# A change to a kernel

A Trainium2 kernel in raw Bass. Each change is traced through the code before it is run; then its result is given, and at the end why.

## The inputs

From the reference program:

~~~python
D_MODEL = 1024
BATCH = 1
SEQ = 256
DEPTH = 2
N_MIXERS = 4
D_FF = 2816
NORM_EPS = 1e-6
GN_EPS = 1e-5
ROPE_THETA = 10000.0
Q_BLOCK = 128
NEG_INF = -1e30
A_HEADS = 16
A_HEAD_DIM = 64
A_PATTERNS = ((128, 1), (512, 4), (2048, 16))
A_GROUPS = len(A_PATTERNS)
A_WIDTH = A_GROUPS * A_HEADS * A_HEAD_DIM
B_HEADS = 16
B_NOPE = 64
B_ROPE = 32
B_QK = B_NOPE + B_ROPE
B_VDIM = 64
B_Q_RANK = 384
B_KV_RANK = 256
C_HEADS = 8
C_KDIM = 128
C_VDIM = 256
C_CHUNK = 128
D_WIDTH = 1024
D_BLOCKS = 4
D_BLOCK = D_WIDTH // D_BLOCKS
D_CONV = 4
LRU_C = 8.0
f32 = jnp.float32
CTX_LEN = 256
GRID_W = 64
MLP_HIDDEN = 4 * D_MODEL
N_MOD = 6
NEG_INF_2 = -1e30
ATTN_HEADS = 16
ATTN_KV_HEADS = 4
ATTN_GROUP = ATTN_HEADS // ATTN_KV_HEADS
HEAD_DIM = D_MODEL // ATTN_HEADS
WINDOW = 128
ATTN_BLOCK = 128
ROPE_BASE = 10000.0
ROPE_AXIS_DIM = HEAD_DIM // 2
ROPE_FREQS = ROPE_AXIS_DIM // 2
GLA_HEADS = 4
GLA_KEY_DIM = D_MODEL // 2
GLA_VAL_DIM = D_MODEL
GLA_DK = GLA_KEY_DIM // GLA_HEADS
def setup_inputs(seed=0):
    out = dict(first_inputs(seed))
    for name, value in second_inputs(seed + 1).items():
        if name != "x":
            out[name + "_2"] = value
    return out
def setup_inputs(seed=0):
    import zlib
    import numpy as np
    out = dict(_drawn_inputs(seed))
    spreads = {}
    factors = {'a_q_gain': 5.801,
     'a_k_gain': 6.342,
     'b_q_a_gain': 6.968,
     'b_kv_a_gain': 3.906,
     'b_q_gain': 7.056,
     'b_k_gain': 6.516,
     'g_pre_mix_2': 5.454,
     'g_post_mix_2': 28.539,
     'g_pre_mlp_2': 23.847,
     'g_post_mlp_2': 31.843,
     'attn_sink_2': 8.0,
     'gla_gate_bias_2': 4.216,
     'gla_g_norm_2': 56.04}
    for name, (base, spread) in spreads.items():
        noise = np.random.default_rng([zlib.crc32(name.encode()), seed]).standard_normal(out[name].shape)
        drawn = base * np.exp(spread * noise) if base else spread * noise
        out[name] = jnp.asarray(drawn.astype(out[name].dtype))
    for name, factor in factors.items():
        out[name] = (out[name] * factor).astype(out[name].dtype)
    return out
~~~

## The kernel

This version passes the check below. Parts that the changes do not touch are left out, as marked.

~~~python
import math
import numpy as np
import concourse.bass as bass
import concourse.mybir as mybir
from concourse.alu_op_type import AluOpType as ALU
F32 = mybir.dt.float32
F32R = mybir.dt.float32r
I32 = mybir.dt.int32
ACT = mybir.ActivationFunctionType
AX = mybir.AxisListType.X
D = 1024
KT = 8
# ... lines 13 to 24 left out
MASK_A = 0
# ... lines 26 to 28 left out
AX_S = 1792
SEL = 1920
# ... lines 31 to 37 stand in the diff
    for tb in range(2):
        t = tb * 128 + p
        n = 128 * (tb + 1)
        s = np.arange(n)[None, :]
# ... lines 42 to 49 stand in the diff
        c[:, MASK_C + tb * 512 + 256:MASK_C + tb * 512 + 512] = np.where(np.abs(t - s) <= 128, 0.0, NEG)
    c[:, IDENT:IDENT + 128] = np.eye(128)
    inv = (np.float32(10000.0) ** (-np.arange(16, dtype=np.float32) * np.float32(2.0) / np.float32(32.0))).astype(np.float32)
    for tb in range(2):
# ... lines 54 to 66 left out
    for at, half in ((0, 32), (32, 16)):
# ... lines 68 to 71 left out
    same = (j // 64) == (i // 64)
    tri = np.concatenate([same & (j <= i), same & (j >= i)], 1).astype(np.int32)
    return c, freq, tri
class Signal:
    def __init__(self, handle, step=1):
        self.handle, self.step, self.n, self.at = handle, step, 0, {}
        self.fresh = set()
    def up(self, key):
        assert key not in self.fresh, key
        self.fresh.add(key)
        self.n += self.step
        self.at[key] = self.n
        return self.handle, self.step
    def name(self, key):
        self.at[key] = self.n
class Idle:
    def then_inc(self, handle, step):
        return self
# ... lines 90 to 96 left out
    def wait_ge(self, signal, key):
        if self.counting:
            return
        value = signal.at[key]
        if self.past.get(signal, 0) < value:
            self.past[signal] = value
            self.e.wait_ge(signal.handle, value)
# ... lines 104 to 110 left out
class Program:
    def __init__(self, nc, A, out):
        self.nc, self.A, self.out = nc, A, out
# ... lines 114 to 117 left out
        self.lin, self.turned, self.summed, self.spread = s["lin"], s["turned"], s["summed"], s["spread"]
        self.scored, self.weighed, self.modded, self.gla_mm = s["scored"], s["weighed"], s["modded"], s["gla_mm"]
        self.hi, self.r_act, self.xh, self.hh, self.silu = s["hi"], s["r_act"], s["xh"], s["hh"], s["silu"]
        self.sq_act, self.evac, self.expd, self.a_step, self.y_act = s["sq_act"], s["evac"], s["expd"], s["a_step"], s["y_act"]
        self.lo, self.r_dve, self.col, self.xl, self.mean = s["lo"], s["r_dve"], s["col"], s["xl"], s["mean"]
        self.diag, self.rstd_, self.gated_, self.prod, self.res = s["diag"], s["rstd"], s["gated"], s["prod"], s["res"]
        self.maxed, self.rotated, self.emptied, self.o_done = s["maxed"], s["rotated"], s["emptied"], s["o_done"]
        self.v_step, self.y_dve, self.mod = s["v_step"], s["y_dve"], s["mod"]
        self.ones, self.sq, self.powd, self.mul, self.hl = s["ones"], s["sq"], s["powd"], s["mul"], s["hl"]
        self.p_step, self.norm, self.res_pool = s["p_step"], s["norm"], s["res_pool"]
        self.ld_x, self.ld_ctx, self.ld_rows, self.ld_ident, self.ld_consts = (s[n] for n in LOADS[:5])
        self.ld_gains, self.ld_pos, self.ld_masks, self.ld_gate, self.store = s["ld_gains"], s["ld_pos"], s["ld_masks"], s["ld_gate"], s["store"]
# ... lines 130 to 143 left out
    def place(self):
        nc = self.nc
        at = (nc.sbuf_base + 63) // 64 * 64
# ... lines 147 to 170 left out
        self.tmp_at = at
        self.TMP = f("TMP", 4096)[:]
# ... lines 173 to 187 stand in the diff
        self.MR = f("MR", 512)[:]
        self.TR = self.small[:, 0:8]
# ... lines 190 to 197 left out
        self.PS = nc.alloc_psum_tensor("PS", [128, 8, 512], F32)
        I = self.CST
        self.ident = I[:, IDENT:IDENT + 128]
        self.phase_views()
    def phase_views(self):
        v, H, X0, X1 = self.view, self.h_at, self.x_at, self.x_at + 16384
        self.stage = [v(base, at, [128, 2048]).rearrange("p (b d) -> p b d", b=2) for base, at in ((X0, 2048), (H, 0))]
        self.rows = v(H, 2048, [128, 384]).rearrange("p (a b) -> p a b", a=3)
# ... lines 206 to 209 left out
        self.aQK = [[v(H, 3072 + 1536 * (2 * i + w), [128, 1536]).rearrange("p (g c) -> p g c", g=3) for w in range(2)] for i in range(2)]
        self.aSM = [v(H, 9216 + 768 * i, [128, 768]) for i in range(2)]
        self.aPT = [v(H, 10752 + 768 * i, [128, 768]) for i in range(2)]
# ... lines 213 to 238 left out
        two = lambda base, at: v(base, at, [128, 1024]).rearrange("p (e t) -> p e t", e=2)
# ... lines 240 to 260 left out
        self.ang_r, self.sn, self.hs = self.ang[:, 224:320], self.ang[:, 320:416], self.ang[:, 416:512]
    def tensor_program(self):
        self.stream, self.parted = [], []
        self.bank, self.bank_of = [[] for _ in range(8)], {}
# ... lines 265 to 323 left out
    def sync_program(self):
        self.start_sp()
        sp, masks = self.sp, {}
        at = [c for c, (src, nk, nn, tag) in enumerate(self.stream) if tag == "grid"][0]
# ... lines 328 to 335 left out
    def load_weights(self, c):
        src, nk, nn, tag = self.stream[c]
# ... lines 338 to 341 left out
    def pe_chunk(self, src, nk, nn, tag=""):
# ... lines 343 to 349 left out
    def act_begin(self, n=1, held=0):
        act = self.act
        for i in range(n):
            self.act_begun += 1
            while self.act_split < len(self.parted) and self.parted[self.act_split] < self.act_begun + AHEAD - (held if i + 1 == n else 0):
                q = self.act_split
                j = self.parted[q]
                _, nk, nn, _ = self.stream[j]
# ... lines 358 to 362 left out
    def dve_begin(self, n=1, held=0):
        dve = self.dve
        for i in range(n):
            self.dve_begun += 1
            while self.dve_split < len(self.parted) and self.parted[self.dve_split] < self.dve_begun + AHEAD - (held if i + 1 == n else 0):
                q = self.dve_split
                j = self.parted[q]
                _, nk, nn, _ = self.stream[j]
# ... lines 371 to 377 left out
    def empties(self, banks, *by):
        for b in banks:
            self.bank[b] = by
    def mm(self, out, l, r, start, stop, skip=False):
        return self.pe.e.matmul(out, l, r, start=start, stop=stop, skip_group_check=skip)
# ... lines 383 to 401 left out
    def pe_linear(self, src, x, b0, T, name, tag="", mid=None):
# ... lines 403 to 406 left out
        for k0 in range(0, nk_all, step):
            nk = min(step, nk_all - k0)
# ... lines 409 to 427 left out
    def pe_tokens(self, src, tag, h, b, at, name, wtag=""):
# ... lines 429 to 431 left out
        for tb in range(2):
# ... lines 433 to 444 left out
        for tb in range(2):
# ... lines 446 to 455 left out
        for tb in range(2):
# ... lines 457 to 462 left out
    def pe_spread(self, tag, h, b):
        pe = self.pe
        dg = self.std[:, 256 * h:256 * h + 256]
        for tb in range(2):
# ... lines 467 to 470 left out
            self.mm(self.PS[:, b, 256 + 128 * tb:384 + 128 * tb], self.ONES, dg[:, o], True, True).then_inc(*self.spread.up((tag, tb)))
    def dve_mean(self, tag, h, ps, summed):
        dve, T = self.dve, self.TR[:, 4 * h:4 * h + 4]
        dve.wait_ge(self.summed, summed)
        dve.e.tensor_scalar(T[:, 2:4], ps, 1.0 / D, EPS, ALU.mult, ALU.add).then_inc(*self.mean.up(tag))
# ... lines 476 to 482 left out
        for tb in range(2):
# ... lines 484 to 488 left out
    def pool_fold(self, SQ, key):
        pool = self.pool
        pool.e.tensor_tensor(SQ[:, 0:2], SQ[:, 0:2], SQ[:, 2:4], ALU.add).then_inc(*self.p_step.up(("fold", key)))
        pool.wait_ge(self.p_step, ("fold", key))
        pool.e.tensor_tensor(SQ[:, 0], SQ[:, 0], SQ[:, 1], ALU.add).then_inc(*self.sq.up(key))
    def tiles(self, t):
        return t.rearrange("p (k t) -> p k t", k=KT)
    def feed_act(self, tag, q, slot, at, ready, free):
# ... lines 497 to 502 left out
        for k in range(4 * q, 4 * q + 4):
            act.e.activation(self.XH[slot][:, k, :], R[:, k, :], ACT.Copy, scale=self.COL[:, at + k:at + k + 1]).then_inc(*self.xh.up((tag, k)))
# ... lines 505 to 524 left out
    def res_dve(self, tag, half, factor):
# ... lines 526 to 528 left out
        dve.e.scalar_tensor_tensor(r, self.PS[:, b0:b0 + 4, 0:256], factor, r, ALU.mult, ALU.add).then_inc(*self.res.up((tag, half)))
# ... lines 530 to 533 left out
    SIZES = [sum(r for _, _, r in group) for group in ROWS]
    def start_sp(self):
        sp, A = self.sp, self.A
        by_tokens = lambda a: a.rearrange("(b p) d -> p b d", p=128)
        sp.e.dma_start(self.CST[:, IDENT:CONST_W], A["const"][:, IDENT:CONST_W]).then_inc(*self.ld_ident.up("ident"))
        sp.e.dma_start(self.stage[1], by_tokens(A["x"][0])).then_inc(*self.ld_x.up("x"))
        for i, group in enumerate(self.ROWS):
            at = 0
            for n, pat, r in group:
                sp.e.dma_start(self.rows[at:at + r, i, :], A[n].rearrange(pat, p=128)).then_inc(*self.ld_rows.up(n))
                at += r
        self.ld_rows.name("rows")
        for c in range(FIRST):
# ... lines 547 to 557 stand in the diff
    def start_pool(self):
        pool = self.pool
# ... lines 560 to 564 left out
    def start_pe(self):
        pe = self.pe
        pe.wait_ge(self.ld_rows, "rows")
        pe.wait_ge(self.ld_ident, "ident")
        for i, n in enumerate(self.SIZES):
            self.tr(self.PS[:, 4 + i, 0:n], self.rows[0:n, i, :], n).then_inc(*self.turned.up(("rows", i)))
# ... lines 571 to 581 left out
    def residual_act(self, h):
        act = self.act
        for k2 in (0, 2):
            act.wait_ge(self.turned, ("residual", h, k2))
            act.e.activation(self.R[:, h, 2 * k2:2 * k2 + 2, :].rearrange("p k t -> p (k t)"), self.PS[:, k2, :], ACT.Copy).then_inc(*self.r_act.up((h, k2)))
# ... lines 587 to 595 left out
    def start_dve(self):
        dve, at = self.dve, 0
        for i, n in enumerate(self.SIZES):
            dve.wait_ge(self.turned, ("rows", i))
# ... lines 600 to 613 left out
        act.e.activation(self.hs, self.ang_r, ACT.Sin, scale=0.5).then_inc(*self.a_step.up("half"))
# ... lines 615 to 626 left out
        hs = self.ang[:, 416:512]
        cs = self.ang[:, 512:608].rearrange("p (b f) -> p b f", b=2)
        self.sn, self.hs, self.ang_r = self.ang[:, 320:416], hs, r
        def chain(key):
            dve.wait_ge(self.v_step, key)
        up = lambda key: self.v_step.up(key)
# ... lines 633 to 730 left out
        nxt, slot, at = self.FEEDS[s]
# ... lines 732 to 742 left out
                act.e.activation(self.tiles(self.TMP[:, 2048:4096])[:, 4 * half:4 * half + 4, :], self.R[:, 1, 4 * half:4 * half + 4, :], ACT.Square).then_inc(*self.sq_act.up(("grid", half)))
# ... lines 744 to 746 left out
        dve, tag, PS = self.dve, f"f{s}", self.PS
# ... lines 748 to 770 left out
        nxt, slot, at = self.FEEDS[s]
# ... lines 772 to 841 left out
    def modulation_pe(self):
        pe, PS = self.pe, self.PS
# ... lines 844 to 851 left out
        before = None
        for l in range(2):
            w = self.A["w_mod_2"][l]
            for n in range(12):
                for k0 in (0, 4):
                    c, wr, _ = self.pe_chunk(w[k0 * 128:k0 * 128 + 512, n * 512:n * 512 + 512], 4, 512, "mod")
# ... lines 858 to 868 left out
                before = (l, n)
# ... lines 870 to 893 left out
    def modulation_dve(self):
        dve = self.dve
        def turn(l, n, b2):
            bm = self.COL[:, 112 + 48 * l + 4 * n:116 + 48 * l + 4 * n].unsqueeze(2).to_broadcast([128, 4, 2])
            dve.wait_ge(self.modded, (l, n))
            dve.e.tensor_tensor(self.MOD[:, l, 4 * n:4 * n + 4, :], self.PS[:, b2, 0:8].rearrange("p (n s) -> p n s", s=2), bm, ALU.add).then_inc(*self.mod.up((l, n, "sum")))
            g = {1: (0, 48, 1.0), 2: (1, 64, 0.0), 4: (2, 80, 1.0), 5: (3, 96, 0.0)}.get(n // 2)
            if n % 2 and g:
# ... lines 902 to 904 left out
                dve.e.scalar_tensor_tensor(self.MA[:, l, a], self.MOD[:, l, 4 * n - 4:4 * n + 4, :], plus, col, ALU.add, ALU.mult).then_inc(*self.mod.up((l, n, "gain")))
            self.mod.name((l, n))
        b2 = yield
        before = None
        for l in range(2):
            for n in range(12):
# ... lines 911 to 914 left out
                before = (l, n)
# ... lines 916 to 929 left out
    def turn_o_act(self, tag, h):
        act = self.act
        for k2 in range(4):
            act.wait_ge(self.turned, (tag, "o", k2))
            act.e.activation(self.XH[h][:, 2 * k2:2 * k2 + 2, :].rearrange("p k t -> p (k t)"), self.PS[:, k2, :], ACT.Copy).then_inc(*self.xh.up((tag, 2 * k2)))
    def turn_o_dve(self, tag, h):
        dve = self.dve
        for k2 in range(4):
            o = slice(2 * k2, 2 * k2 + 2)
# ... lines 939 to 956 left out
            self.feed_dve(nxt, half, 0, at, [(self.res, (tag, half))], self.x_free(nxt))
    def attn_out_pool(self, tag, nxt):
# ... lines 959 to 969 stand in the diff
            b = i % 2
# ... lines 971 to 974 left out
                self.empties([7], (self.mean, "dil"))
# ... lines 976 to 982 stand in the diff
                for tb in range(2):
                    o = pair * 256 + tb * 128
                    m = self.tr(PS[:, b, o:o + 128], QR[kind][:, tb * 256 + pair * 128:tb * 256 + pair * 128 + 128])
# ... lines 986 to 1015 stand in the diff
                    m = self.tr(PS[:, b, i * 128:i * 128 + 128], self.aSM[u][:, (c0 + i) * 128:(c0 + i) * 128 + 128])
                m.then_inc(*self.turned.up(("dil", "p", hs, s, c0)))
# ... lines 1018 to 1033 stand in the diff
            m.then_inc(*self.weighed.up(("dil", hs, s)))
        for hs in range(-1, 4):
            for i in range(10):
                if hs + 1 < 4 and i < 9:
# ... lines 1038 to 1049 stand in the diff
                self.empties([7], (self.o_done, ("dil", hs)))
        self.attn_out_pe("dil", self.aO, (self.o_done, ("dil", 3)), w_out)
    def dilated_act(self):
        act, PS = self.act, self.PS
        nm, den, sq = self.small[:, 34:36], self.small[:, 40:48], self.aT[0]
        squared = None
        def proj(hs, i):
            nonlocal squared
            g, kind = divmod(i, 3)
            b, hb = i % 2, hs % 2
            act.wait_ge(self.lin, ("dil", hs, i))
            if kind == 2:
# ... lines 1062 to 1064 left out
                for tb in range(2):
                    t = act.e.activation(self.aV[hb][:, g, 256 * tb:256 * tb + 256], PS[:, b, 256 * tb:256 * tb + 256], ACT.Copy, scale=self.TR[:, 4 + tb:5 + tb])
# ... lines 1067 to 1072 left out
        def turn(hs, i):
            kind, g = self.DIL_TURN[i]
            act.wait_ge(self.turned, ("dil", kind, hs, g))
            if hs > 1:
                act.wait_ge(self.weighed, ("dil", hs - 2, 7))
# ... lines 1078 to 1084 stand in the diff
            if hs:
# ... lines 1086 to 1098 stand in the diff
                    self.act_begin()
                if hs + 1 < 4 and i in self.DIL_TURN:
# ... lines 1101 to 1110 stand in the diff
                    self.fill_act(0)
        self.attn_out_act("dil", "f1", 16)
    def dilated_dve(self):
        dve, PS = self.dve, self.PS
        ss, rs = self.small[:, 16:24], self.small[:, 24:32]
        mx, nm = self.small[:, 32:34], self.small[:, 34:36]
        den, rd = self.small[:, 40:48], self.small[:, 48:56]
# ... lines 1118 to 1120 left out
        def proj(hs, i):
            if (hs, i) == (0, 0):
                self.dve_mean("dil", 1, PS[:, 7, 256:258], "dil")
            if i % 3 < 2:
                dve.wait_ge(self.sq_act, ("dil", hs, i))
                if self.past_norm:
                    dve.wait_ge(self.norm, self.past_norm)
# ... lines 1128 to 1144 stand in the diff
            g, kind = divmod(i, 3)
            b = i % 2
# ... lines 1147 to 1150 left out
            dve.e.tensor_tensor(h8(XR[kind]), h8(PS[:, b, :]), rs.unsqueeze(2).to_broadcast([128, 8, 64]), ALU.mult).then_inc(*self.emptied.up(("dil", kind, hs, g)))
            dve.wait_ge(self.emptied, ("dil", kind, hs, g))
            dve.e.tensor_tensor(a, x, bc(C, 0, 64), ALU.mult).then_inc(*self.v_step.up(("dil", "cos", hs, i)))
            dve.wait_ge(self.v_step, ("dil", "cos", hs, i))
            dve.wait_ge(self.p_step, ("dil", "sin", hs, i))
            dve.e.tensor_tensor(q, q, a, ALU.add).then_inc(*self.rotated.up(("dil", kind, hs, g)))
        def turn_p(hs, s):
            u = s % 2
            dve.wait_ge(self.turned, ("dil", "p", hs, s, 0))
            if (hs, s) > (0, 1):
                dve.wait_ge(self.weighed, ("dil", hs, s - 2) if s > 1 else ("dil", hs - 1, s + 6))
            b = self.bank_of["dil", "p", hs, s, 0]
            dve.e.tensor_copy(self.aPT[u][:, 0:384], PS[:, b, 0:384]).then_inc(*self.emptied.up(("dil", "p", hs, s)))
        self.past_norm = None
        for hs in range(-1, 4):
            for i in range(10):
# ... lines 1167 to 1178 stand in the diff
                continue
            dve.wait_ge(self.weighed, ("dil", hs, 7))
# ... lines 1181 to 1188 left out
    def dilated_pool(self):
        pool = self.pool
        ss, rs = self.small[:, 16:24], self.small[:, 24:32]
        XR, QR = [self.TMP[:, 512 * i:512 * i + 512] for i in range(2)], [self.TMP[:, 1024 + 512 * i:1536 + 512 * i] for i in range(2)]
        f = lambda t: t.rearrange("p (b h d) -> p b h d", b=2, h=4)
        two = lambda t: t.rearrange("p (b h) -> p b h", b=2)
# ... lines 1195 to 1197 left out
        for hs in range(4):
            for i in range(9):
                g, kind = divmod(i, 3)
# ... lines 1201 to 1210 left out
                pool.e.tensor_scalar(rs, ss, 1.0 / 64, EPS, ALU.mult, ALU.add).then_inc(*self.p_step.up(key("mean")))
# ... lines 1212 to 1214 left out
                pool.e.tensor_tensor(two(rs), two(rs), tr(4), ALU.mult).then_inc(*self.norm.up(("dil", hs, i)))
# ... lines 1216 to 1230 left out
    def latent_pe(self):
        pe, PS = self.pe, self.PS
# ... lines 1233 to 1235 left out
        spare = 1
# ... lines 1237 to 1244 left out
        for _ in range(FILL_LATENTS):
# ... lines 1246 to 1254 left out
        def up(src, kt0, nk, nn, b0, name):
            c, wh, wl = self.pe_chunk(src, nk, nn)
            for tb in range(2):
                xs = slice(tb * 128, tb * 128 + 128)
                for k in range(nk):
                    pe.wait_ge(self.lo, c)
                    pe.wait_ge(self.xl, ("latc", kt0 + k))
                    if k == 0:
                        self.pe_bank(b0 + tb)
                    m = self.mm3(PS[:, b0 + tb, 0:nn], (self.bCH[:, kt0 + k, xs], self.bCL[:, kt0 + k, xs]), (wh[:, k, :], wl[:, k, :]), k == 0, k == nk - 1)
            m.then_inc(*self.lin.up(c))
            self.lin.name(name)
# ... lines 1267 to 1278 left out
        def score(hs, hd):
            b = 4 + hd % 2
            q, k = self.bQK[hs % 2]
            self.pe_bank(b)
            for w in range(2):
                pe.wait_ge(self.evac, ("lat", w, hs, 1))
            for tb in range(2):
                o, n = 128 * tb, 128 + 128 * tb
                m = self.mm(PS[:, b, o:o + n], q[:, hd, tb * 128:tb * 128 + 128], k[:, hd, 0:n], True, True)
            m.then_inc(*self.scored.up(("lat", hs, hd)))
            self.empties([b], (self.maxed, ("lat", hs, hd)))
        def turn_p(hs, hd):
            nonlocal spare
            b = spare = 7 - spare
            pe.wait_ge(self.expd, ("lat", hs, hd))
            self.pe_bank(b)
            for i in range(3):
                m = self.tr(PS[:, b, i * 128:i * 128 + 128], self.bSM[hd % 2][:, i * 128:i * 128 + 128])
            m.then_inc(*self.turned.up(("lat", "p", hs, hd)))
            self.bank_of["lat", "p", hs, hd] = b
            self.empties([b], (self.emptied, ("lat", "p", hs, hd)))
        def pv(hs, hd):
            pe.wait_ge(self.emptied, ("lat", "p", hs, hd))
            pe.wait_ge(self.evac, ("lat", "v", hs))
            if hd == 0:
                self.pe_bank(7)
            for tb in range(2):
                for kb in range(tb + 1):
                    i = tb + kb
                    m = self.mm(PS[:, 7, tb * 256 + hd * 64:tb * 256 + hd * 64 + 64], self.bPT[hd % 2][:, i * 128:i * 128 + 128], self.bV[hs % 2][:, kb, hd, :], kb == 0, kb == tb)
            m.then_inc(*self.weighed.up(("lat", hs, hd)))
        for hs in range(-1, 4):
# ... lines 1311 to 1332 left out
    def latent_act(self):
        act, PS, sm, CQ = self.act, self.PS, self.small, self.bCQ
# ... lines 1335 to 1348 left out
        before = (self.evac, ("lat", "in", 2))
        for tb in range(2):
            for i, (a, z) in enumerate(((0, 384), (384, 640))):
                act.wait_ge(*before)
                act.e.activation(junk[:, 0:z - a], CQ[:, tb, a:z], ACT.Square, accum_out=ss[:, 2 * i + tb:2 * i + tb + 1]).then_inc(*self.sq_act.up(("lat", "c", tb, i)))
                before = (self.sq_act, ("lat", "c", tb, i))
        for tb in range(2):
            act.wait_ge(*before)
            act.e.activation(junk[:, 0:32], CQ[:, tb, 640:672], ACT.Square, accum_out=sskr[:, tb:tb + 1]).then_inc(*self.sq_act.up(("lat", "kr", tb)))
            before = (self.sq_act, ("lat", "kr", tb))
        for _ in range(FILL_LATENTS):
# ... lines 1360 to 1388 left out
        def score(hs, hd):
            u = hd % 2
            SM = self.bSM[u]
            act.wait_ge(self.v_step, ("lat", "neg", hs, hd))
            if hs:
                act.wait_ge(self.v_step, ("lat", "recip", hs - 1))
            for tb in range(2):
                o, n = 128 * tb, 128 + 128 * tb
                t = act.e.activation(SM[:, o:o + n], SM[:, o:o + n], ACT.Exp, bias=nm[:, 2 * u + tb:2 * u + tb + 1], accum_out=den[:, tb * 4 + hd:tb * 4 + hd + 1])
            t.then_inc(*self.expd.up(("lat", hs, hd)))
        self.act_settle()
        for hs in range(-1, 4):
# ... lines 1401 to 1418 left out
    def latent_dve(self):
        dve, PS, sm, CQ = self.dve, self.PS, self.small, self.bCQ
        rs, sskr = sm[:, 20:24], sm[:, 24:26]
        ss8, rs8 = [sm[:, 32:40], sm[:, 128:136]], [sm[:, 40:48], sm[:, 136:144]]
        mx, nm, den, rd = sm[:, 48:52], sm[:, 52:56], sm[:, 56:64], sm[:, 64:72]
# ... lines 1424 to 1433 left out
        for tb in range(2):
# ... lines 1435 to 1437 left out
        for _ in range(FILL_LATENTS):
# ... lines 1439 to 1482 left out
        def score(hs, hd):
            b, u = 4 + hd % 2, hd % 2
            SM = self.bSM[u]
            dve.wait_ge(self.scored, ("lat", hs, hd))
            if (hs, hd) > (0, 1):
                dve.wait_ge(self.turned, ("lat", "p", hs, hd - 2) if hd > 1 else ("lat", "p", hs - 1, hd + 2))
            for tb in range(2):
                o, n = 128 * tb, 128 + 128 * tb
                t = dve.e.tensor_tensor_reduce(SM[:, o:o + n], PS[:, b, o:o + n], self.CST[:, MASK_B + o:MASK_B + o + n], 1.0, -3e38, ALU.add, ALU.max, mx[:, 2 * u + tb:2 * u + tb + 1])
            t.then_inc(*self.maxed.up(("lat", hs, hd)))
            dve.wait_ge(self.maxed, ("lat", hs, hd))
            dve.e.tensor_scalar(nm[:, 2 * u:2 * u + 2], mx[:, 2 * u:2 * u + 2], -1.0, None, ALU.mult).then_inc(*self.v_step.up(("lat", "neg", hs, hd)))
        def turn_p(hs, hd):
            dve.wait_ge(self.turned, ("lat", "p", hs, hd))
            if (hs, hd) > (0, 1):
                dve.wait_ge(self.weighed, ("lat", hs, hd - 2) if hd > 1 else ("lat", hs - 1, hd + 2))
            b = self.bank_of["lat", "p", hs, hd]
            dve.e.tensor_copy(self.bPT[hd % 2], PS[:, b, 0:384]).then_inc(*self.emptied.up(("lat", "p", hs, hd)))
        for hs in range(-1, 4):
# ... lines 1502 to 1564 left out
        for hs in range(4):
# ... lines 1566 to 1609 left out
    def to_y_dve(self, key, half, h, p, lin, before):
        dve = self.dve
        y, _ = self.y_of(half, h)
# ... lines 1613 to 1735 left out
        PS = self.PS
# ... lines 1737 to 1798 left out
        PS = self.PS
# ... lines 1800 to 1820 left out
        per, nb = 4096 // T, 1024 // T
# ... lines 1822 to 1847 left out
        per, nb = 4096 // T, 1024 // T
# ... lines 1849 to 1884 left out
    def mlp_dve(self, l):
        per = 16 if l else 8
        for grp in range(32 // per):
# ... lines 1888 to 1891 left out
            before = lambda half, h: self.y_made(grp == 1, ("mlp", l, grp - 1, half, h))
# ... lines 1893 to 1906 left out
        per, nb = 4096 // T, 1024 // T
# ... lines 1908 to 1933 left out
    def grid_pe(self):
        pe, PS, TMP = self.pe, self.PS, self.TMP
# ... lines 1936 to 1978 left out
        spare = 3
# ... lines 1980 to 1996 left out
        def score(g, i):
            seg, hd, o = self.GRID_STEPS[i]
            pair, j = divmod(hd, 2)
            n = 512 if seg else 256
            rows = slice(64 * j, 64 * j + 64)
            tb = 2 * seg + o
            b = 4 + i % 2
            pe.wait_ge(self.evac, ("grid", "q", g, pair))
            pe.wait_ge(self.emptied, ("grid", "k", 3))
            self.pe_bank(b)
            self.mm(PS[:, b, 0:n], self.cQT[g % 2][rows, pair, tb * 128:tb * 128 + 128], self.cKT[rows, g, 0:n], True, True).then_inc(*self.scored.up(("grid", g, i)))
            self.empties([b], (self.maxed, ("grid", g, i)))
        def turn_p(g, i):
            nonlocal spare
            n = 4 if self.GRID_STEPS[i][0] else 2
            b = spare = self.GRID_SPARE[spare]
            pe.wait_ge(self.expd, ("grid", g, i))
            self.pe_bank(b)
            for k in range(n):
                m = self.tr(PS[:, b, k * 128:k * 128 + 128], self.cSM[i % 2][:, k * 128:k * 128 + 128])
            m.then_inc(*self.turned.up(("grid", "p", g, i)))
            self.bank_of["grid", "p", g, i] = b
            self.empties([b], (self.emptied if i % 2 else self.evac, ("grid", "p", g, i)))
        def pv(g, i):
            seg, hd, o = self.GRID_STEPS[i]
            n = 4 if seg else 2
            pe.wait_ge(self.emptied if i % 2 else self.evac, ("grid", "p", g, i))
            pe.wait_ge(self.evac, ("grid", "in", 5, 1))
            if i % 8 == 0:
                self.pe_bank(7)
            for k in range(n):
                m = self.mm(PS[:, 7, o * 256 + hd * 64:o * 256 + hd * 64 + 64], self.cPT[i % 2][:, k * 128:k * 128 + 128], self.cV[:, k, g * 64:g * 64 + 64], k == 0, k == n - 1)
            m.then_inc(*self.weighed.up(("grid", g, i)))
            if i % 8 == 7:
                self.empties([7], (self.o_done, ("grid", g, seg)))
        for _ in queries(0):
# ... lines 2033 to 2049 left out
    def grid_act(self):
        act, PS, TMP = self.act, self.PS, self.TMP
# ... lines 2052 to 2056 left out
        self.prenorm_act("grid", 1, 0, 0, self.tiles(TMP[:, 0:2048]))
# ... lines 2058 to 2064 left out
        act.e.activation(xr, PS[:, 1, :], ACT.Copy).then_inc(*self.evac.up(("grid", "in", 4, 1)))
        act.wait_ge(self.lin, ("grid", "in", 5))
        for h in range(2):
            act.e.activation(self.cV[:, 2 * h:2 * h + 2, :].rearrange("p b c -> p (b c)"), PS[:, 2 + h, :], ACT.Copy).then_inc(*self.evac.up(("grid", "in", 5, h)))
        self.act_begin()
        def queries(g):
# ... lines 2071 to 2081 left out
            act.e.activation(qf[s][:, 0:2, :].rearrange("p b n -> p (b n)"), PS[:, 0, :], ACT.Copy).then_inc(*self.evac.up(("grid", "in", g, 0)))
            act.wait_ge(self.p_step, ("grid", "turn", g - 1 if g else 4, 1))
            act.e.activation(xr, PS[:, 1, :], ACT.Copy).then_inc(*self.evac.up(("grid", "in", g, 1)))
# ... lines 2085 to 2087 left out
            for pair in range(2):
                act.wait_ge(self.turned, ("grid", "q", g, pair))
                if g > 1:
                    act.wait_ge(self.weighed, ("grid", g - 2, 15))
                act.e.activation(self.cQT[s][:, pair, :], PS[:, self.bank_of["grid", "q", g, pair], :], ACT.Copy).then_inc(*self.evac.up(("grid", "q", g, pair)))
        def score(g, i):
            seg, hd, o = self.GRID_STEPS[i]
            u, n = i % 2, 512 if seg else 256
            act.wait_ge(self.v_step, ("grid", "neg", g, i))
            if g:
                act.wait_ge(self.v_step, ("grid", "recip", g - 1, seg))
            act.e.activation(self.cSM[u][:, 0:n + 1], self.cSM[u][:, 0:n + 1], ACT.Exp, bias=nm[:, u:u + 1], scale=0.125, accum_out=dens[seg][:, 4 * o + hd:4 * o + hd + 1]).then_inc(*self.expd.up(("grid", g, i)))
        def turn_p(g, i):
            if i % 2:
                return
            n = 4 if self.GRID_STEPS[i][0] else 2
            act.wait_ge(self.turned, ("grid", "p", g, i))
            if (g, i) > (0, 1):
                act.wait_ge(self.weighed, ("grid", g, i - 2) if i > 1 else ("grid", g - 1, i + 14))
            act.e.activation(self.cPT[0][:, 0:n * 128], PS[:, self.bank_of["grid", "p", g, i], 0:n * 128], ACT.Copy).then_inc(*self.evac.up(("grid", "p", g, i)))
        for _ in queries(0):
            pass
        for g in range(4):
            nxt = queries(g + 1) if g < 3 else iter(())
            for i in range(18):
                if i < 16:
                    score(g, i)
                if i % 2 == 1:
                    next(nxt, None)
                if 1 <= i < 17:
                    turn_p(g, i - 1)
            for _ in nxt:
# ... lines 2120 to 2123 left out
    def grid_dve(self):
        dve, PS = self.dve, self.PS
# ... lines 2126 to 2132 stand in the diff
        self.prenorm_dve("grid", 1, 0, 0, self.tiles(self.TMP[:, 0:2048]), [(self.res, ("f3", 1))])
        for g in range(4):
            dve.wait_ge(self.turned, ("grid", "k", g))
            dve.e.tensor_copy(self.cKT[:, g, :], PS[:, 4 + g % 2, :]).then_inc(*self.emptied.up(("grid", "k", g)))
        self.dve_begin()
        def score(g, i):
            seg, hd, o = self.GRID_STEPS[i]
            b, u, n = 4 + i % 2, i % 2, 512 if seg else 256
            SM = self.cSM[u]
            col = sk8[:, 4 * g + hd:4 * g + hd + 1]
            dve.wait_ge(self.scored, ("grid", g, i))
            dve.wait_ge(self.ld_masks, "grid")
            dve.wait_ge(self.v_step, ("grid", "sink"))
            if (g, i) > (0, 1):
                dve.wait_ge(self.turned, ("grid", "p", g, i - 2) if i > 1 else ("grid", "p", g - 1, i + 14))
            dve.e.tensor_tensor_reduce(SM[:, 0:n], PS[:, b, 0:n], self.CST[:, 512 * o:512 * o + n], 1.0, col, ALU.add, ALU.max, mx[:, u:u + 1]).then_inc(*self.maxed.up(("grid", g, i)))
            dve.e.tensor_copy(SM[:, n:n + 1], col)
            dve.wait_ge(self.maxed, ("grid", g, i))
            dve.e.tensor_scalar(nm[:, u:u + 1], mx[:, u:u + 1], -0.125, None, ALU.mult).then_inc(*self.v_step.up(("grid", "neg", g, i)))
        def turn_p(g, i):
            if i % 2 == 0:
                return
            n = 4 if self.GRID_STEPS[i][0] else 2
            dve.wait_ge(self.turned, ("grid", "p", g, i))
            if (g, i) > (0, 1):
                dve.wait_ge(self.weighed, ("grid", g, i - 2) if i > 1 else ("grid", g - 1, i + 14))
            dve.e.tensor_copy(self.cPT[1][:, 0:n * 128], PS[:, self.bank_of["grid", "p", g, i], 0:n * 128]).then_inc(*self.emptied.up(("grid", "p", g, i)))
        def pv(g, i):
            if i % 8 < 7:
                return
            seg = i // 8
            dve.wait_ge(self.weighed, ("grid", g, i))
            dve.e.reciprocal(rd, dens[seg]).then_inc(*self.v_step.up(("grid", "recip", g, seg)))
            dve.wait_ge(self.v_step, ("grid", "recip", g, seg))
            for o in range(2):
                dst = self.cO[:, 2 * seg + o, g * 256:g * 256 + 256].rearrange("p (h d) -> p h d", h=4)
                t = dve.e.tensor_tensor(dst, PS[:, 7, o * 256:o * 256 + 256].rearrange("p (h d) -> p h d", h=4),
                                        rd[:, 4 * o:4 * o + 4].unsqueeze(2).to_broadcast([128, 4, 64]), ALU.mult)
            t.then_inc(*self.o_done.up(("grid", g, seg)))
# ... lines 2172 to 2209 left out
                pool.e.tensor_tensor(x[:, b], x[:, b], C[:, b].unsqueeze(1).to_broadcast([128, 4, 64]), ALU.mult).then_inc(*self.p_step.up(("grid", "cos", n, b)))
# ... lines 2211 to 2215 left out
    def gla_sp(self):
        sp, A = self.sp, self.A
# ... lines 2218 to 2228 left out
    def gla_pe(self):
        pe, PS = self.pe, self.PS
# ... lines 2231 to 2239 left out
        for k in range(KT):
            xh, xl, _ = self.x_both(("mlp0n1", "mlp0n0"))(k)
# ... lines 2242 to 2282 left out
        def chunks(h, d):
# ... lines 2284 to 2294 left out
            for i in range(4):
# ... lines 2296 to 2302 left out
                else:
                    c = i - 1 if d == 0 else 4 - i
                    rows = slice(64 * (c % 2), 64 * (c % 2) + 64)
# ... lines 2306 to 2344 left out
        act, PS = self.act, self.PS
# ... lines 2346 to 2409 left out
        for _ in ahead:
# ... lines 2411 to 2439 left out
        dve, PS = self.dve, self.PS
# ... lines 2441 to 2492 left out
        for _ in ahead:
# ... lines 2494 to 2573 left out
        for _ in ahead:
# ... lines 2575 to 2607 left out
    def finish_sp(self):
        sp = self.sp
# ... lines 2610 to 2638 left out
~~~

## The check

Each version is built for the chip and then run in the instruction-level simulator with its race detector on. The run must end, and the outputs must be finite and agree with the reference within bounds. A version can fail by a data race, a semaphore race, a deadlock, NaN or inf, wrong values, a read of memory that it has not written, or a refusal by the build. The simulator fills memory that was never written with NaN and refuses most reads of bytes that still belong to an earlier tile. The race detector takes semaphore waits and drains, with what follows from them, as order. Queue order serves between TensorE's matmuls and transposes, except in the row-tile case below; on another engine it does not order a compute instruction's write after an earlier compute instruction's read, whatever the distance. It also counts as data races, when nothing orders them, two engines on one PSUM bank and 32-partition quadrant, reads included; two matmuls from different row tiles of one tiling mode into one bank and quadrant; and two Pool instructions in which different Q7 cores both read or both write the same 16 partitions, the cores being counted from each operand's start partition. A wait on an engine's compute instruction covers its earlier compute instructions. Most reads of SBUF or PSUM bytes last written under another tensor's name are refused, padding included.

## Change 1, to the kernel above

~~~diff
--- before.py
+++ after.py
@@ -31,7 +31,8 @@
 CONST_W = 1922
 MASK_C = 1922
 RESET = 2946
-CONST_ALL = 3458
+MASK_X = 3458
+CONST_ALL = 3714
 def constants():
     c = np.zeros((128, CONST_ALL), np.float32)
     p = np.arange(128)[:, None]
@@ -42,8 +43,10 @@
         causal = s <= t
         for g, (window, dil) in enumerate(((128, 1), (512, 4), (2048, 16))):
             ok = causal & (t - s <= window) & ((t - s) % dil == 0)
-            at = MASK_A + (0 if tb == 0 else 384) + g * n
+            at = MASK_A + (768 if tb == 0 else 0) + g * n
             c[:, at:at + n] = np.where(ok, 0.0, NEG)
+        if tb:
+            c[:, MASK_X:MASK_X + 256] = c[:, MASK_A + 512:MASK_A + 768]
         at = MASK_B + (0 if tb == 0 else 128)
         c[:, at:at + n] = np.where(causal, 0.0, NEG)
         s = np.arange(256)[None, :]
@@ -173,15 +176,17 @@
         self.std = f("std", 512)[:]
         self.rstd_at = at
         self.rstd = f("rstd", 512)[:]
-        self.cst_at = at
-        self.CST = f("CST", CONST_W)[:]
+        self.cst_at = at + 1024
+        masks = f("CST", 256 + CONST_W)[:]
+        self.XMASK, self.CST = masks[:, 0:256], masks[:, 256:]
+        self.aM = [self.CST[:, MASK_A + 768:MASK_A + 1152], [self.CST[:, MASK_A:MASK_A + 768], masks[:, MASK_A:MASK_A + 768]]]
         self.TRI = sb("TRI", [128, 256], I32, self.cst_at + 2048)[:]
         self.FRQ = f("FRQ", 48)[:]
         self.ONES = f("ONES", 128)[:]
         self.MH = f("MH", 16)[:]
         self.COL = f("COL", 240)[:]
         self.TAB = f("TAB", 2 * 4 * 64 + 2 * 2 * 96 + 2 * 2 * 32)[:]
-        self.small = f("small", 512)[:]
+        self.small = f("small", 256)[:]
         self.MOD = f("MOD", 192)[:].rearrange("p (l n s) -> p l n s", l=2, s=2)
         self.MA = f("MA", 128)[:].rearrange("p (l a k s) -> p l a k s", l=2, a=4, s=2)
         self.CS = f("CS", 256)[:].rearrange("p (k m) -> p k m", k=KT)
@@ -547,11 +552,12 @@
             self.load_weights(c)
         sp.e.dma_start(self.stage[0], by_tokens(A["ctx_2"][0])).then_inc(*self.ld_ctx.up("ctx"))
         sp.e.dma_start(self.CST[:, 0:IDENT], A["const"][:, 0:IDENT]).then_inc(*self.ld_consts.up("masks"))
+        sp.e.dma_start(self.XMASK, A["const"][:, MASK_X:MASK_X + 256]).then_inc(*self.ld_consts.up("mask before"))
         sp.e.dma_start(self.FRQ, A["freq"]).then_inc(*self.ld_consts.up("freq"))
         self.ld_consts.name("consts")
         for n, a, z in (("a_q_gain", 0, 64), ("a_k_gain", 64, 128), ("b_q_gain", 128, 224), ("b_k_gain", 224, 320)):
             sp.e.dma_start(self.gbc[:, a:z], A[n][0].partition_broadcast(128)).then_inc(*self.ld_gains.up(n))
-        sp.e.dma_start(self.small[:, 496:512], A["attn_sink_2"][0].partition_broadcast(128)).then_inc(*self.ld_gains.up("sink"))
+        sp.e.dma_start(self.small[:, 232:248], A["attn_sink_2"][0].partition_broadcast(128)).then_inc(*self.ld_gains.up("sink"))
         self.ld_gains.name("gains")
         with self.nc.allow_non_contiguous_dma(reason="256 positions"):
             sp.e.dma_start(self.posi, A["positions"][0].rearrange("(b p) -> p b", p=128)).then_inc(*self.ld_pos.up("pos"))
@@ -959,11 +965,19 @@
         for half in range(2):
             self.feed_pool(nxt, half, [(self.res, (tag, half))], [])
     DIL_TURN = {2: (0, 0), 4: (1, 0), 5: (0, 1), 7: (1, 1), 8: (0, 2), 9: (1, 2)}
+    def dil_step(self, s):
+        pair, r = divmod(s, 4)
+        tb, j = divmod(r, 2)
+        flat = self.PS[:, 2:5, :].rearrange("p b n -> p (b n)")
+        at = (768 if tb else 1024) * j
+        return 2 * pair + j, tb, flat[:, at:at + 384 * (tb + 1)]
+    def dil_order(self, s):
+        return (2, 0, 1) if s % 4 == 3 else (0, 1, 2)
     def dilated_pe(self):
         pe, PS = self.pe, self.PS
         w_in, w_out = self.A["a_w_in"][0], self.A["a_w_out"][0]
         QR = [self.TMP[:, 1024 + 512 * i:1536 + 512 * i] for i in range(2)]
-        spare = 3
+        spare = 5
         def proj(hs, i):
             g, kind = divmod(i, 3)
             c0 = kind * 3072 + g * 1024 + hs * 256
@@ -976,7 +990,7 @@
         def turn(hs, i):
             nonlocal spare
             kind, g = self.DIL_TURN[i]
-            b = spare = 9 - spare
+            b = spare = 11 - spare
             pe.wait_ge(self.rotated, ("dil", kind, hs, g))
             self.pe_bank(b)
             for pair in range(2):
@@ -986,30 +1000,38 @@
             m.then_inc(*self.turned.up(("dil", kind, hs, g)))
             self.bank_of["dil", kind, hs, g] = b
             self.empties([b], (self.evac, ("dil", kind, hs, g)))
-        def score(hs, s):
-            hd, tb = divmod(s, 2)
-            pair, j = divmod(hd, 2)
-            hb, u = hs % 2, s % 2
+        def scores(hs, s0):
+            hb, tb = hs % 2, s0 // 2 % 2
             n = 128 * (tb + 1)
-            rows = slice(64 * j, 64 * j + 64)
-            b = 2 + 2 * u
-            flat = PS[:, b:b + 2, :].rearrange("p b n -> p (b n)")
-            banks = [b, b + 1] if tb else [b]
-            for x in banks:
+            for x in (2, 3, 4) if tb else (2, 4):
                 self.pe_bank(x)
-            for g in range(3):
-                q = self.aQK[hb][0][rows, g, pair * 256 + tb * 128:pair * 256 + tb * 128 + 128]
-                k = self.aQK[hb][1][rows, g, pair * 256:pair * 256 + n]
-                pe.wait_ge(self.evac, ("dil", 0, hs, g))
-                pe.wait_ge(self.evac, ("dil", 1, hs, g))
-                m = self.mm(flat[:, g * n:g * n + n], q, k, True, True)
-            m.then_inc(*self.scored.up(("dil", hs, s)))
-            self.empties(banks, (self.maxed, ("dil", hs, s)))
+            for i in range(3):
+                for s in (s0, s0 + 1):
+                    hd, _, out = self.dil_step(s)
+                    pair, j = divmod(hd, 2)
+                    rows = slice(64 * j, 64 * j + 64)
+                    g = self.dil_order(s)[i]
+                    q = self.aQK[hb][0][rows, g, pair * 256 + tb * 128:pair * 256 + tb * 128 + 128]
+                    k = self.aQK[hb][1][rows, g, pair * 256:pair * 256 + n]
+                    for p in range(3):
+                        pe.wait_ge(self.evac, ("dil", 0, hs, p))
+                        pe.wait_ge(self.evac, ("dil", 1, hs, p))
+                    if tb and i == 2 and s == s0:
+                        pe.wait_ge(self.scored, ("dil corner", hs, s0))
+                    m = self.mm(out[:, i * n:i * n + n], q, k, True, True)
+                    if tb and i == 0 and s > s0:
+                        m.then_inc(*self.scored.up(("dil corner", hs, s0)))
+                    if i == 2:
+                        m.then_inc(*self.scored.up(("dil", hs, s)))
+            self.empties([2], (self.maxed, ("dil", hs, s0)))
+            self.empties([4], (self.maxed, ("dil", hs, s0 + 1)))
+            if tb:
+                self.empties([3], (self.maxed, ("dil", hs, s0 + 1)))
         def turn_p(hs, s):
             nonlocal spare
-            u, n = s % 2, 3 * (s % 2 + 1)
+            u, n = s % 2, 3 * (s // 2 % 2 + 1)
             for c0 in range(0, n, 3):
-                b = spare = 9 - spare
+                b = spare = 11 - spare
                 pe.wait_ge(self.expd, ("dil", hs, s))
                 self.pe_bank(b)
                 for i in range(3):
@@ -1018,16 +1040,17 @@
                 self.bank_of["dil", "p", hs, s, c0] = b
                 self.empties([b], (self.evac if c0 else self.emptied, ("dil", "p", hs, s)))
         def pv(hs, s):
-            hd, tb = divmod(s, 2)
+            hd, tb, _ = self.dil_step(s)
             u, hb = s % 2, hs % 2
             nk = tb + 1
             for i in range(3 * nk):
-                g, kb = divmod(i, nk)
+                o, kb = divmod(i, nk)
+                g = self.dil_order(s)[o]
                 pe.wait_ge(self.emptied, ("dil", "p", hs, s))
                 if tb:
                     pe.wait_ge(self.evac, ("dil", "p", hs, s))
                 pe.wait_ge(self.evac, ("dil", "v", hs, g))
-                if s < 2:
+                if s == 0:
                     self.pe_bank(7)
                 m = self.mm(PS[:, 7, tb * 256 + hd * 64:tb * 256 + hd * 64 + 64], self.aPT[u][:, i * 128:i * 128 + 128],
                             self.aV[hb][:, g, kb * 256 + hd * 64:kb * 256 + hd * 64 + 64], i == 0, i == 3 * nk - 1)
@@ -1038,12 +1061,14 @@
                     proj(hs + 1, i)
                 if hs + 1 < 4 and i in self.DIL_TURN:
                     turn(hs + 1, i)
-                if hs >= 0 and i < 8:
-                    score(hs, i)
-                if hs >= 0 and 1 <= i < 9:
+                if hs >= 0 and i in (0, 2, 4, 6):
+                    scores(hs, i)
+                if hs >= 0 and i in (1, 3, 5, 7):
                     turn_p(hs, i - 1)
-                if hs >= 0 and i >= 2:
+                    turn_p(hs, i)
+                if hs >= 0 and i in (2, 4, 6, 8):
                     pv(hs, i - 2)
+                    pv(hs, i - 1)
                 if hs == 3 and i in FILL_DILATED:
                     self.pe_mods.send((0, 1))
             if hs >= 0:
@@ -1078,7 +1103,7 @@
             b = self.bank_of["dil", kind, hs, g]
             act.e.activation(self.aQK[hs % 2][kind][:, g, :], PS[:, b, :], ACT.Copy).then_inc(*self.evac.up(("dil", kind, hs, g)))
         def score(hs, s):
-            hd, tb = divmod(s, 2)
+            hd, tb, _ = self.dil_step(s)
             u = s % 2
             SM = self.aSM[u][:, 0:384 * (tb + 1)]
             act.wait_ge(self.v_step, ("dil", "neg", hs, s))
@@ -1086,13 +1111,13 @@
                 act.wait_ge(self.v_step, ("dil", "recip", hs - 1))
             act.e.activation(SM, SM, ACT.Exp, bias=nm[:, u:u + 1], accum_out=den[:, tb * 4 + hd:tb * 4 + hd + 1]).then_inc(*self.expd.up(("dil", hs, s)))
         def turn_p(hs, s):
-            if s % 2 == 0:
+            if s // 2 % 2 == 0:
                 return
             act.wait_ge(self.turned, ("dil", "p", hs, s, 3))
             if (hs, s) > (0, 1):
                 act.wait_ge(self.weighed, ("dil", hs, s - 2) if s > 1 else ("dil", hs - 1, s + 6))
             b = self.bank_of["dil", "p", hs, s, 3]
-            act.e.activation(self.aPT[1][:, 384:768], PS[:, b, 0:384], ACT.Copy).then_inc(*self.evac.up(("dil", "p", hs, s)))
+            act.e.activation(self.aPT[s % 2][:, 384:768], PS[:, b, 0:384], ACT.Copy).then_inc(*self.evac.up(("dil", "p", hs, s)))
         for hs in range(-1, 4):
             for i in range(10):
                 if hs + 1 < 4 and i < 9:
@@ -1101,10 +1126,12 @@
                     turn(hs + 1, i)
                 if hs + 1 < 4 and i < 9:
                     proj(hs + 1, i)
-                if hs >= 0 and i < 8:
+                if hs >= 0 and i in (0, 2, 4, 6):
                     score(hs, i)
-                if hs >= 0 and 1 <= i < 9:
+                    score(hs, i + 1)
+                if hs >= 0 and i in (1, 3, 5, 7):
                     turn_p(hs, i - 1)
+                    turn_p(hs, i)
                 if hs >= 0:
                     self.act_settle()
                 if hs == 3 and i in FILL_DILATED:
@@ -1128,17 +1155,15 @@
                 self.past_norm = ("dil", hs, i)
                 dve.e.tensor_reduce(ss, h8(self.aT[0]), AX, ALU.add).then_inc(*self.v_step.up(("dil", "sum", hs, i)))
         def score(hs, s):
-            tb, u = s % 2, s % 2
-            n = 128 * (tb + 1)
-            b = 2 + 2 * u
-            flat = PS[:, b:b + 2, :].rearrange("p b n -> p (b n)")
-            SM = self.aSM[u][:, 0:3 * n]
-            mask = self.CST[:, MASK_A + 384 * tb:MASK_A + 384 * tb + 3 * n]
+            u = s % 2
+            hd, tb, PSM = self.dil_step(s)
+            SM = self.aSM[u][:, 0:384 * (tb + 1)]
+            mask = self.aM[1][u] if tb else self.aM[0]
             dve.wait_ge(self.scored, ("dil", hs, s))
             dve.wait_ge(self.ld_consts, "consts")
             if (hs, s) > (0, 1):
-                dve.wait_ge(self.turned, ("dil", "p", hs, s - 2, 3 * tb) if s > 1 else ("dil", "p", hs - 1, s + 6, 3 * tb))
-            dve.e.tensor_tensor_reduce(SM, flat[:, 0:3 * n], mask, 1.0, -3e38, ALU.add, ALU.max, mx[:, u:u + 1]).then_inc(*self.maxed.up(("dil", hs, s)))
+                dve.wait_ge(self.turned, ("dil", "p", hs, s - 2, 3 - 3 * tb) if s > 1 else ("dil", "p", hs - 1, s + 6, 3))
+            dve.e.tensor_tensor_reduce(SM, PSM, mask, 1.0, -3e38, ALU.add, ALU.max, mx[:, u:u + 1]).then_inc(*self.maxed.up(("dil", hs, s)))
             dve.wait_ge(self.maxed, ("dil", hs, s))
             dve.e.tensor_scalar(nm[:, u:u + 1], mx[:, u:u + 1], -1.0, None, ALU.mult).then_inc(*self.v_step.up(("dil", "neg", hs, s)))
         def rotate(hs, i):
@@ -1167,12 +1192,14 @@
                 if hs + 1 < 4 and i < 9:
                     self.dve_begin()
                     proj(hs + 1, i)
-                if hs >= 0 and i < 8:
+                if hs >= 0 and i in (0, 2, 4, 6):
                     score(hs, i)
+                    score(hs, i + 1)
                 if hs + 1 < 4 and i < 9 and i % 3 < 2:
                     rotate(hs + 1, i)
-                if hs >= 0 and 1 <= i < 9:
+                if hs >= 0 and i in (1, 3, 5, 7):
                     turn_p(hs, i - 1)
+                    turn_p(hs, i)
                 if hs == 3 and i in FILL_DILATED:
                     self.dve_mods.send(1)
             if hs < 0:
@@ -2126,7 +2153,7 @@
         sk8 = self.small[:, 88:104]
         mx, nm = self.small[:, 104:106], self.small[:, 106:108]
         dens, rd = [self.small[:, 160 + 8 * i:168 + 8 * i] for i in range(2)], self.small[:, 116:124]
-        dve.e.tensor_scalar(sk8, self.small[:, 496:512], 8.0, None, ALU.mult).then_inc(*self.v_step.up(("grid", "sink")))
+        dve.e.tensor_scalar(sk8, self.small[:, 232:248], 8.0, None, ALU.mult).then_inc(*self.v_step.up(("grid", "sink")))
         self.dve_begin()
         self.dve_mean("grid", 1, PS[:, 4:6, 0], ("grid", 1))
         self.dve_spread("grid", 1, 4)
~~~

### Trace

1. Hunks in order.
- Constants: `MASK_X`=3458, `CONST_ALL`=3714. The tb 1 mask moves to columns 0:768, the tb 0 mask to 768:1152. `MASK_X` copies columns 512:768.
- `place`: `CST` gains 256 leading columns (`XMASK`), `cst_at` gains 1024 bytes, `aM` views are added, `small` shrinks to 256.
- `start_sp`: one more DMA on `ld_consts`; the sink goes to `small[:, 232:248]`.
- `dil_step`, `dil_order`: new step map; scores go to flat banks 2:5.
- `turn`, `turn_p` on PE: spare banks 6/5 instead of 6/3.
- `scores`: two steps interleaved, new increment `"dil corner"` on `scored`.
- `pv`: uses `dil_order`; `pe_bank(7)` only at `s == 0`.
- PE, ACT and DVE loops: steps in pairs.
- ACT `score`/`turn_p`: new map, `aPT[s % 2]`.
- DVE `score`: new mask, source and wait.
- `grid_dve`: sink columns.

2. Step map. s=0..3 give (hd, tb, flat columns): (0,0,0:384), (1,0,1024:1408), (0,1,0:768), (1,1,768:1536); s=4..7 repeat with hd 2,3. Bank 2 is flat 0:512, bank 3 is 512:1024, bank 4 is 1024:1536. For tb 1, s0 writes banks 2,2,3 at i=0,1,2, and s0+1 writes banks 3,4,4. No matmul output crosses a bank. Even steps use rows 0:64, odd steps rows 64:128, so they are different row tiles.

3. Do two row tiles meet in one bank? For tb 1 the issue order is: A0 (bank 2), B0 (bank 3, increments corner), A1 (2), B1 (4), wait corner, A2 (3), B2 (4). B0 and A2 share bank 3, and `pe.wait_ge(self.scored, ("dil corner", hs, s0))` orders them. For tb 0, A uses bank 2 only and B bank 4 only. Across calls, bank 2 is always rows 0:64 and bank 4 rows 64:128; bank 3 is released by `maxed` of s0+1, which follows `scored` of both steps. Each matmul has start and stop set, so clearing bank 3's bits at A2 is harmless: the Trainium skill, PSUM — Partial Sum Buffer, states that `first_mm` clears bits and not data.

4. DVE reads against PE writes. DVE `score(s0)` waits `scored ("dil", hs, s0)`, raised by A2. It reads banks 2,3 (tb 1) or bank 2 (tb 0); the only later score matmul, B2, writes bank 4. `score(s0+1)` reads banks 3,4 after B2. Transposes go to 5/6, `proj` to 0/1, `pv` to 7. Bank 5 was free before only between tb 1 scores; its prior emptier is tracked by `pe_bank`, whose body is left out. ACT reads 5/6 only, and each bank has a single emptier named in `empties`. No shared bank results.

5. `scored` values. Per hs: s0=0 gives 2 increments, s0=2 gives 3 (corner, s2, s3), total 10. Keys are distinct. All come from matmuls, which the Trainium skill, TensorE: Matmul & The Clock Gate, states complete in program order, so each value has one meaning.

6. Masks. `masks[:, 0:768]` is `XMASK` followed by `CST[:, 0:512]`, that is groups 2,0,1 of tb 1, matching `dil_order` (2,0,1) for s%4==3, where u=1. For s%4==2, u=0 takes `CST[:, 0:768]`, groups 0,1,2. tb 0 takes 768:1152 with n=128. The total is still 1152 columns, so `MASK_B` is untouched. The copy to `MASK_X` runs at tb=1 after the g loop. `ld_consts.name("consts")` follows the added DMA, so the wait covers the full count of three DMAs. `XMASK` is written under the name CST before any read. `TRI` at `cst_at + 2048` keeps its offset relative to `self.CST`, given `at` is the start of the tensor. Space: +1024 and −1024 bytes.

7. `small` at 256 columns. Printed uses reach 176 (`dens`), and 232:248 for the sink. `posi`, `gbc`, `ang` and the GLA views are defined in left-out lines, so other uses cannot be checked. 232:248 collides with no printed slice.

8. `aSM[u]` reuse on DVE. Step s overwrites `aSM[s%2]`, last read by PE transposes of step s−2. For s=2 (tb 1), s−2=0 has tb 0, last key c0=0 = 3−3. For s=4 (tb 0), s−2=2 has c0 0,3, key 3. For s=0,1 with hs>0, steps 6,7 are tb 1, key 3. All keys exist. The guard `(hs, s) > (0, 1)` skips (0,0) and (0,1). Columns 384:768 at s=2 were last read at step 6 of hs−1, covered by the wait at s=0.

9. `mx`, `nm`. DVE writes `nm[:, u]` at step s after waiting `turned p s−2`, which follows `expd s−2`, the ACT read of it. `mx[:, u]` at step s is rewritten after the same chain, which includes `neg s−2`. `den` columns tb*4+hd remain distinct, and ACT waits `recip hs−1`.

10. `aPT` reuse. DVE `turn_p` writes `aPT[u][:, 0:384]` after `weighed s−2`. ACT writes `aPT[s%2][:, 384:768]` for s in 2,3,6,7 after `weighed s−2`; the previous reader of those columns is step s−4, earlier on PE, so covered. `aPT[0]` has 768 columns. `pv` waits `evac p` exactly when tb is 1, where ACT raises it.

11. Bank 7. `pv` of s=0 calls `pe_bank(7)` at i=2 before any write of this hs; s=1 follows on the same queue, full 128 rows. Groups are issued whole, one after another, with disjoint columns. `weighed 7` is the last. V group `g = dil_order(s)[o]` matches the score column order.

12. Deadlock on spare banks? At i=3 on PE: `proj(hs+1,3)`, `turn_p(2)` takes X (DVE empties), Y (ACT empties); `turn_p(3)` waits `expd 3`, takes X after `emptied p 2`, Y after `evac p 2`. DVE `turn_p(2)` needs `turned p 2,0` and `weighed 0` (PE i=2). Before it, DVE runs `proj` and `rotate` of i=3, which need `lin` from PE `proj(3)`, already issued, and ACT's square at i=3, which precedes ACT `turn_p`. ACT `turn_p(2)` needs `turned p 2,3`, issued. At i=5 and 7, PE `turn` precedes `turn_p` and needs `rotated` of i=3 and i=4; ACT `turn` precedes ACT `proj`, and waits only on that PE `turn`. At i=4, PE `scores(4)` needs `maxed 2,3` (DVE i=2); DVE `score(4)` needs `turned p 2,3` (PE i=3); `pv(2)`, `pv(3)` need emptiers of i=3. `scores` waits all six `evac` keys, raised in the previous hs pass up to i=9. At hs=3 the modulation fills use banks passed as `(0, 1)`; `FILL_DILATED` and those bodies are left out. No cycle appears in the printed lines.

13. Weighing. No fault was found in the printed lines. The riskiest new access is the pair of row-tile matmuls B0 and A2 in bank 3, closed by `pe.wait_ge(self.scored, ("dil corner", hs, s0))`. The remaining doubt is unseen uses of `small` above column 256 or at 232:248, and earlier use of bank 5. The forecast is a pass.

Verdict before the run: it passes the check (chance of passing: 77 in 100).

### Result

The version passed the check.

## Why change 1 passed

A near version failed with a data race:

~~~text
PsumBankConflict: PSUM bank conflict (core 0): PE WRITE(PS) and the earlier PE WRITE(PS) both use PSUM bank 3, partitions 0-31, and nothing orders them: the earlier instruction is PE instruction #2247 and engine PE is only synchronized with PE instructions through #2190. PSUM collision: two Tensor Engine matmuls from different row tiles (stationary operands at SBUF partitions 64 and 0, tiling mode 64x128) write the same PSUM bank quadrant (partitions 0-127 and 0-127) without ordering. The PE array runs different row tiles of one tiling mode concurrently; on trn2 this is NRT error 1004 (PSUM_COLLISION) at 4 or more fp32 columns per matmul and silently wrong sums at 1-2 columns.
[cut]
~~~

From that version to this one:

~~~diff
--- before.py
+++ after.py
@@ -1017,5 +1017,9 @@
                         pe.wait_ge(self.evac, ("dil", 0, hs, p))
                         pe.wait_ge(self.evac, ("dil", 1, hs, p))
+                    if tb and i == 2 and s == s0:
+                        pe.wait_ge(self.scored, ("dil corner", hs, s0))
                     m = self.mm(out[:, i * n:i * n + n], q, k, True, True)
+                    if tb and i == 0 and s > s0:
+                        m.then_inc(*self.scored.up(("dil corner", hs, s0)))
                     if i == 2:
                         m.then_inc(*self.scored.up(("dil", hs, s)))
~~~

The riskiest place is PSUM bank 3 in `scores` when tb is 1. `dil_step` lays the two steps end to end over banks 2 to 4: s0 at flat columns 0:768, s0+1 at 768:1536. With n = 256, s0+1 writes 768:1024 at i=0 from `rows` 64:128, and s0 writes 512:768 at i=2 from `rows` 0:64. Both ranges are bank 3, on all 128 partitions.

The rule comes from the Trainium skill, PSUM — Partial Sum Buffer: two TensorE writes from different row tiles of one tiling mode into one bank and quadrant collide unless software orders them. Disjoint columns in the bank give no protection, and queue order does not serve across row tiles. The message agrees with the page.

The order is made by `m.then_inc(*self.scored.up(("dil corner", hs, s0)))` on the i=0 matmul of s0+1 and `pe.wait_ge(self.scored, ("dil corner", hs, s0))` before the i=2 matmul of s0.

The near version lacks both lines. Its message names bank 3, two PE writes and stationary operands at partitions 64 and 0, which fits this pair: the earlier write from rows 64:128, the later from rows 0:64. A chip run of either version: not run.

The trace in hindsight. Step 3 decided it: it found the two row tiles in bank 3 and the `"dil corner"` wait between them.

Step 4 is right in "Bank 5 was free before only between tb 1 scores". The old code wrote `flat[:, g * n:g * n + n]` from `b = 4` with n = 256, columns 0:768, so tb 1 scores filled half of bank 5, and `empties(banks, ...)` tracked it. Step 4 is false in "ACT reads 5/6 only": ACT's `proj` reads `PS[:, b, 256 * tb:256 * tb + 256]` with `b = i % 2`, which is banks 0 and 1; the change leaves that read as it was.

Step 12 is false in "waits only on that PE `turn`": ACT's `turn` also has `act.wait_ge(self.weighed, ("dil", hs - 2, 7))` for `hs > 1`. That `weighed` comes from an earlier pass of the loop, so the wait adds no cycle.

Steps 4, 6, 7 and 12 rested on left-out lines: `pe_bank`, the value of `at`, other `small` views, `FILL_DILATED`. The pass settles these: no out-of-bounds use of the 256-column `small`, and, for the simulator only, no bank 5 race and no deadlock.

To carry over. When a change interleaves matmuls whose operands start at different partitions (here 0 and 64) and packs their outputs end to end in PSUM, map each output's columns to banks. Every bank and quadrant written from both row tiles of one tiling mode needs a wait or an explicit drain between the two matmuls, even where their columns are disjoint.
